# A change to a kernel

A Trainium2 kernel in Tile. Each change is traced through the code before it is run; then its result is given, and at the end why.

## The inputs

From the reference program:

~~~python
D_MODEL = 1024
BATCH = 1
SEQ = 512
DEPTH = 1
DEC_BATCH = 8
DEC_SEQ = 16
PAST_LEN = 1024
CHUNK = 64
A_GROUPS = 4
A_GDIM = 64
A_WIDTH = A_GROUPS * A_GDIM
SGU_LEN = 128
B_HEADS = 4
B_DK = 64
B_DV = 2 * B_DK
B_WIDTH = B_HEADS * B_DV
B_QK = B_HEADS * 2 * B_DK
QBLK = 128
C_HEADS = 4
C_DK = 64
C_DV = 64
C_WIDTH = C_HEADS * C_DV
CONV_W = 4
C_QKV = C_HEADS * (2 * C_DK + C_DV)
D_MIX = A_WIDTH + B_WIDTH + C_WIDTH
P_A = 2 * A_WIDTH
P_B = 2 * B_QK + B_WIDTH
P_C = C_QKV + C_WIDTH + 2 * C_HEADS
P_IN = P_A + P_B + P_C
PEER_HEADS = 8
PEER_NKEYS = 128
PEER_N = PEER_NKEYS * PEER_NKEYS
PEER_DQ = 256
PEER_TOPK = 16
PEER_BLOCK = 512
DN_ALPHA = (2 * DEPTH) ** 0.25
DN_BETA = (8 * DEPTH) ** -0.25
LN_EPS = 1e-5
kernel_name = "hybrid_stream_encoder_step"
_first_inputs = setup_inputs
_narrow_inputs = setup_inputs
~~~

The reference program's inputs, by name, type and shape:

~~~text
x_prompt: float32 [1, 512, 1024]
x_sample: float32 [8, 16, 1024]
cache_k: float32 [1, 8, 1024, 4, 128]
cache_v: float32 [1, 8, 1024, 4, 128]
state_gdn: float32 [1, 8, 4, 64, 64]
state_conv: float32 [1, 8, 3, 768]
c_prompt: float32 [1, 1024]
c_sample: float32 [8, 1024]
w_ada: float32 [1, 1024, 6144]
b_ada: float32 [1, 6144]
w_in: float32 [1, 1024, 3080]
sgu_ln_g: float32 [1, 4, 64]
sgu_ln_b: float32 [1, 4, 64]
sgu_w: float32 [1, 4, 128, 128]
sgu_b: float32 [1, 4, 128]
lam_q1: float32 [1, 64]
lam_k1: float32 [1, 64]
lam_q2: float32 [1, 64]
lam_k2: float32 [1, 64]
diff_norm_g: float32 [1, 128]
conv_w: float32 [1, 4, 768]
gdn_a_log: float32 [1, 4]
gdn_dt_bias: float32 [1, 4]
gdn_norm_g: float32 [1, 64]
w_out: float32 [1, 1024, 1024]
ln1_g: float32 [1, 1024]
ln1_b: float32 [1, 1024]
peer_wq: float32 [1, 1024, 2048]
peer_keys: float32 [1, 8, 2, 128, 128]
expert_u: float32 [1, 16384, 1024]
expert_v: float32 [1, 16384, 1024]
ln2_g: float32 [1, 1024]
ln2_b: float32 [1, 1024]
~~~

## The kernel

This version passes the check below. Parts that the changes do not touch are left out, as marked.

~~~python
import itertools
import math
from contextlib import ExitStack
import numpy as np
import concourse.bacc as bacc
import concourse.bass as bass
import concourse.tile as tile
from concourse import mybir
from concourse.bass_utils import run_bass_kernel_spmd
F32 = mybir.dt.float32
F32R = mybir.dt.float32r
BF16 = mybir.dt.bfloat16
U32 = mybir.dt.uint32
AF = mybir.ActivationFunctionType
ALU = mybir.AluOpType
AX = mybir.AxisListType
PSUM = bass.MemoryType.PSUM
DRAM = bass.MemoryType.DRAM
P = 128
D = 1024
NT = 5
NTOK = 640
NP = 512
NB = 8
TS = 16
PAST = 1024
NK = PAST + TS
ALPHA = 2.0 ** 0.25
EPS = 1e-5
LAM0 = 0.8 - 0.6 * math.exp(-0.3 * 0)
SLOPES = [2.0 ** (-2.0 * (h + 1)) for h in range(4)]
LEVELS = [1, 2, 4, 8, 16, 32]
NEG = -1e30
_C = {}
# ... lines 35 to 37 left out
    cols, parts, at = {}, [], 0
    def put(name, a):
        nonlocal at
        a = np.ascontiguousarray(a, np.float32).reshape(P, -1)
        cols[name] = (at, at + a.shape[1])
        parts.append(a)
        at += a.shape[1]
# ... lines 45 to 48 left out
    sel = np.zeros((P, 9))
# ... lines 50 to 74 left out
        same = (k // c) == (i // c)
# ... lines 76 to 85 left out
CST, COLS, NC_, NM_ = _consts()
def layout(I):
    f = lambda n: np.asarray(I[n])
    c = np.ascontiguousarray
    A = {}
# ... lines 91 to 95 left out
    same = ((r // 32)[:, None] == (i // 32)[None, :]) & ((r % TS)[:, None] == (i % 32)[None, :])
# ... lines 97 to 111 left out
    A["sgub"] = np.concatenate([bs, np.tile(bs[:TS], (NB, 1))], 1)
# ... lines 113 to 127 left out
OUTS = [
# ... lines 129 to 133 left out
]
def lanes(*gens):
    live = [[st, i, g, sc] for i, (g, st, sc) in enumerate(gens)]
    while live:
        live.sort(key=lambda r: (r[0], r[1]))
        r = live[0]
        try:
            c = next(r[2])
            r[0] += (1.0 if c is None else c) * r[3]
        except StopIteration:
            live.pop(0)
def body(tc, I, O, stop=None, dbg=None):
# ... lines 146 to 149 left out
    def T(pool, shape, tag, dt=F32, **kw):
        uid[0] += 1
        return pool.tile(list(shape), dt, tag=tag, name=f"{tag}_{uid[0]}", **kw)
    def pool(st, name, bufs=1, side="left"):
        return st.enter_context(tc.tile_pool(name=name, bufs=bufs, side=side, reuse_waits="tile"))
    def pspool(st, name):
        return st.enter_context(tc.tile_pool(name=name, bufs=1, space=PSUM, reuse_waits="tile"))
    def dump(name, ap, sl=None):
        if name in dbg:
            nc.sync.dma_start(out=dbg[name] if sl is None else dbg[name][sl], in_=ap)
    V, S, G, PE = nc.vector, nc.scalar, nc.gpsimd, nc.tensor
    def mm(out, lhsT, rhs, start=True, stop=True, **kw):
        PE.matmul(out, lhsT=lhsT, rhs=rhs, start=start, stop=stop, **kw)
    cp = pool(es, "cp")
    wk = pool(es, "wk", bufs=2)
    dp = es.enter_context(tc.tile_pool(name="dp", bufs=1, space=DRAM))
# ... lines 166 to 168 left out
    def C(name):
        a, b = COLS[name]
        return cst[:, a:b] if a < NC_ else mask[0][:, a - NC_:b - NC_]
    ident = C("ident")
    def transpose(out, in_):
        PE.transpose(out, in_, ident)
# ... lines 175 to 177 left out
        V.tensor_scalar(out=x, in0=v, scalar1=add, scalar2=None, op0=ALU.add)
        y = T(wk, [P, n], f"rqy{tag}", U32)
        V.tensor_scalar(out=y, in0=x.bitcast(U32), scalar1=1, scalar2=None, op0=ALU.logical_shift_right)
        V.tensor_scalar(out=y, in0=y, scalar1=-1.0, scalar2=1597463007.0, op0=ALU.mult, op1=ALU.add)
# ... lines 182 to 190 left out
    def ln_norm(out, x, tag):
        st = T(wk, [P, 2, 6], tag + "st")
        for h in range(2):
            V.bn_stats(out=st[:, h, :], in_=x[:, h * 512:h * 512 + 512])
        mv = T(wk, [P, 2], tag + "mv")
        V.bn_aggr(out=mv, in_=st)
        rs = T(wk, [P, 1], tag + "rs")
        rsqrt(rs, mv[:, 1:2], EPS, tag)
        V.tensor_scalar(out=out, in0=x, scalar1=mv[:, 0:1], scalar2=rs, op0=ALU.subtract, op1=ALU.mult)
    def split(raw, hi, lo, e_lo):
        S.copy(out=hi, in_=raw)
        e_lo.tensor_tensor(out=lo, in0=raw, in1=hi.bitcast(F32), op=ALU.subtract)
# ... lines 203 to 205 left out
    def tok_out(pair, t):
        return pair[0][t * P:(t + 1) * P, :] if t < 4 else pair[1]
    rw = pool(es, "rw")
# ... lines 209 to 214 left out
    def M(n):
        m_at[0] += n
        assert m_at[0] <= D
        return misc[:, m_at[0] - n:m_at[0]]
# ... lines 219 to 237 left out
    def yc(t, a, b):
        if t == 4:
            return ycs[:, a:b]
        return ya[:, t, a:b] if b <= 256 else ycp[t][:, a - 256:b - 256]
    def vtok(t, a, b):
        return vt[:, t, a:b] if t < 4 else vts.rearrange("p h d -> p (h d)")[:, a:b]
# ... lines 244 to 249 left out
    def xbuf(shape, dt=F32):
        uid[0] += 1
        t = rg.tile([P, D], F32, tag="x", name=f"x_{uid[0]}", bufs=3)
        n = int(np.prod(shape[1:]))
        v = t[0:shape[0], 0:n]
        if len(shape) == 3:
            v = v.rearrange("p (a b) -> p a b", a=shape[1])
        return v
    RAW = 8 * 264
    def load(ap):
        t = T(rg, [P, RAW], "raw", bufs=3)
        v = t[:, 0:ap.shape[1] * ap.shape[2]].rearrange("p (a b) -> p a b", a=ap.shape[1])
        nc.sync.dma_start(out=v, in_=ap)
        return v
# ... lines 264 to 284 left out
    def fbank():
        return T(pp, [P, 512], "fp", bufs=3)
# ... lines 287 to 293 left out
    def ada_mm(pm, w, r):
        for g in range(4):
            mm(pm[32 * g:32 * g + 32, :], cT[:, 4 * r + g, :], w[:, g, :], r == 0, r == 1)
# ... lines 297 to 307 left out
        S.copy(out=ms, in_=pm)
        yield
        pt = fbank()
# ... lines 311 to 316 left out
        V.tensor_scalar(out=modT[:, w4, half * 4:half * 4 + 4, :], in0=src,
                        scalar1=1.0 if which in (1, 4) else 0.0, scalar2=None, op0=ALU.add)
    def tail_off(gens):
        keep = []
        for g in gens:
            try:
                next(g)
                keep.append(g)
            except StopIteration:
                pass
        gens[:] = keep
    pend = []
    def x_tile(t):
        nc.sync.dma_start(out=xns[t], in_=I["x"][t * P:(t + 1) * P, :])
        ln_norm(xns[t], xns[t], "ln")
# ... lines 332 to 350 left out
    def split_w(raw):
        hi = T(rg, [P, RAW], "whi", F32R)
        lo = T(rg, [P, RAW], "wlo", F32R)
        n = raw.shape[1] * raw.shape[2]
        v = [x[:, 0:n].rearrange("p (a b) -> p a b", a=8) for x in (hi, lo)]
        split(raw, v[0], v[1], G)
        return v
    def unit_tok(w, t, n):
        pt = T(pp, [P, 512], "mm", bufs=4)
        r = slice(t * P, (t + 1) * P)
        k = 0
        for a, b in ((hTh, w[0]), (hTl, w[0]), (hTh, w[1])):
            for dc in range(8):
                mm(pt[:, 0:n], a[:, dc, r], b[:, dc, 0:n], k == 0, k == 23)
                k += 1
        return pt
    def unit_feat(w, c0):
        b2 = [T(pp, [P, 512], "mm", bufs=4) for _ in range(2)]
        k = 0
        for a, b in ((w[0], hTh), (w[0], hTl), (w[1], hTh)):
            for dc in range(8):
                for s in range(2):
                    mm(b2[s][:, 0:320], a[:, dc, c0:c0 + P], b[:, dc, 320 * s:320 * s + 320], k == 0, k == 23)
                k += 1
        return b2
    def f_z(pt, t, c):
        S.activation(zs[:, t, :], pt[:, 0:256], AF.Silu)
        V.tensor_copy(out=ab[:, t, :], in_=pt[:, 256:264])
        return
        yield
# ... lines 381 to 384 left out
        S.copy(out=pre[:, 3:323], in_=b2[0][:, 0:320])
        S.copy(out=pre[:, 323:515], in_=b2[1][:, 0:192])
        G.tensor_copy(out=prs[:, :, 0:3], in_=sconv[:, cc])
        S.copy(out=prs[:, :, 3:3 + TS], in_=b2[1][:, 192:320].rearrange("p (b t) -> p b t", b=NB))
        G.tensor_copy(out=tails[:, cc, 0:3], in_=pre[:, NP:NP + 3])
        G.tensor_copy(out=tails[:, cc, 3:27].rearrange("p (b t) -> p b t", b=NB), in_=prs[:, :, TS:TS + 3])
# ... lines 391 to 398 left out
        pt, pu = fbank(), fbank()
        for t in range(NT):
            transpose((pt[:, t * P:(t + 1) * P] if t < 4 else pu[:, 0:P]), cv[:, t * P:(t + 1) * P])
        V.tensor_copy(out=qkv[:, 0:4, cc * P:(cc + 1) * P], in_=pt.rearrange("p (t c) -> p t c", t=4))
        S.copy(out=qkv[:, 4, cc * P:(cc + 1) * P], in_=pu[:, 0:P])
    def f_u(pt, t, c):
        S.activation(yc(t, 0, 256), pt[:, 0:256], AF.Gelu_apprx_tanh)
        return
        yield
# ... lines 408 to 421 left out
        V.tensor_tensor(out=vg, in0=vg, in1=lng, op=ALU.mult)
        V.tensor_tensor(out=vg, in0=vg, in1=lnb, op=ALU.add)
# ... lines 424 to 434 left out
    def f_k(pt, t, c):
        kt = T(rg, [P, 256], "kt", bufs=3)
        S.copy(out=kt, in_=pt[:, 0:256])
        nc.scalar.dma_start(out=tok_out(nk_out, t)[:, 256 * c:256 * c + 256], in_=kt)
        yield
        pk = fbank()
        for h in range(2):
            transpose(pk[:, h * P:(h + 1) * P], kt[:, h * P:(h + 1) * P])
        dst = kT[:, 2 * c:2 * c + 2, t * P:(t + 1) * P] if t < 4 else kTs[:, 2 * c:2 * c + 2, :]
        V.tensor_copy(out=dst, in_=pk[:, 0:256].rearrange("p (h t) -> p h t", h=2))
    def f_v(pt, t, c):
        dst = vtok(t, 256 * c, 256 * c + 256)
        S.copy(out=dst, in_=pt[:, 0:256])
        nc.scalar.dma_start(out=tok_out(nv_out, t)[:, 256 * c:256 * c + 256], in_=dst)
        return
        yield
    def f_q(b2, h):
        S.activation(qT[:, h, 0:320], b2[0][:, 0:320], AF.Copy, scale=0.125)
        V.tensor_scalar(out=qT[:, h, 320:512], in0=b2[1][:, 0:192], scalar1=0.125, scalar2=None, op0=ALU.mult)
        V.tensor_scalar(out=qTs[:, h, :], in0=b2[1][:, 192:320], scalar1=0.125, scalar2=None, op0=ALU.mult)
        return
        yield
# ... lines 457 to 461 left out
    def fetch(i):
        if i < len(jobs):
            if jobs[i] == "ada":
                loaded[i] = [load(I["wada"][na[0], r]) for r in range(2)]
                na[0] += 1
            else:
                loaded[i] = load(I["w_z"] if jobs[i][0] == "z" else I["w_a"][jobs[i][0]])
    def prep(i):
        while i < len(jobs) and jobs[i] == "ada":
            i += 1
        if i < len(jobs) and i not in ready:
            ready[i] = split_w(loaded.pop(i))
# ... lines 474 to 479 left out
    def h_tile(t):
        hm = xbuf([P, 8, P])
        modulate(hm, xns[t], t, 0, 1, fbank)
        r = slice(t * P, (t + 1) * P)
        split(hm, hTh[:, :, r], hTl[:, :, r], V)
# ... lines 485 to 489 left out
        def bc4(ap):
            return ap.unsqueeze(1).to_broadcast([P, NT, 4])
# ... lines 492 to 494 left out
        V.tensor_tensor(out=xa, in0=ab[:, :, 0:4], in1=bc4(dtb), op=ALU.add)
        V.tensor_scalar(out=xm, in0=xa, scalar1=-1.0, scalar2=None, op0=ALU.mult)
        V.tensor_tensor(out=xm, in0=xm, in1=xa, op=ALU.max)
        S.activation(xe, xm, AF.Exp, scale=-1.0)
        V.tensor_scalar(out=xm, in0=xe, scalar1=2.0, scalar2=None, op0=ALU.add)
        V.reciprocal(out=xm, in_=xm)
        V.tensor_tensor(out=xe, in0=xe, in1=xm, op=ALU.mult)
        V.tensor_tensor(out=xm, in0=xe, in1=xe, op=ALU.mult)
        pol = T(wk, [P, NT, 4], "pol", bufs=1)
        V.tensor_scalar(out=pol, in0=xm, scalar1=1.0 / 17.0, scalar2=None, op0=ALU.mult)
        for q in (15, 13, 11, 9, 7, 5, 3):
            V.scalar_tensor_tensor(out=pol, in0=pol, scalar=1.0 / q, in1=xm, op0=ALU.add, op1=ALU.mult)
        V.scalar_tensor_tensor(out=pol, in0=pol, scalar=1.0, in1=xe, op0=ALU.add, op1=ALU.mult)
        V.tensor_scalar(out=xa, in0=xa, scalar1=0.0, scalar2=None, op0=ALU.max)
        V.scalar_tensor_tensor(out=xa, in0=pol, scalar=2.0, in1=xa, op0=ALU.mult, op1=ALU.add)
        ea = T(wk, [P, 4], "ea", bufs=1)
        S.activation(ea, alog, AF.Exp)
        V.tensor_scalar(out=ea, in0=ea, scalar1=-1.0, scalar2=None, op0=ALU.mult)
        V.tensor_tensor(out=g_all, in0=xa, in1=bc4(ea), op=ALU.mult)
        S.activation(beta, ab[:, :, 4:8], AF.Exp, scale=-1.0)
        V.tensor_scalar(out=beta, in0=beta, scalar1=1.0, scalar2=None, op0=ALU.add)
        V.reciprocal(out=beta, in_=beta)
        lq = T(wk, [P, 2, 64], "lq", bufs=1)
        V.tensor_tensor(out=lq, in0=small[:, 512:640].rearrange("p (a d) -> p a d", a=2),
                        in1=small[:, 640:768].rearrange("p (a d) -> p a d", a=2), op=ALU.mult)
        l2 = T(wk, [P, 2], "l2", bufs=1)
        V.tensor_reduce(out=l2, in_=lq, axis=AX.X, op=ALU.add)
        S.activation(l2, l2, AF.Exp)
        V.tensor_tensor(out=nlam, in0=l2[:, 1:2], in1=l2[:, 0:1], op=ALU.subtract)
        V.tensor_scalar(out=nlam, in0=nlam, scalar1=-LAM0, scalar2=None, op0=ALU.add)
        V.tensor_scalar(out=dng8, in0=dng, scalar1=1.0 - LAM0, scalar2=None, op0=ALU.mult)
# ... lines 526 to 567 left out
        pt = fbank()
        for k in range(3):
            transpose(pt[0:27, k * P:(k + 1) * P], tails[:, 3 * hf + k, :])
        V.tensor_copy(out=tl[:, hf * 384:hf * 384 + 384], in_=pt[0:27, 0:384])
# ... lines 572 to 578 left out
    ac = pool(es, "ac")
# ... lines 580 to 591 left out
    def attn_norm(pl, t, osb, sq):
        V.tensor_tensor(out=sq, in0=osb, in1=osb, op=ALU.mult)
        ss = T(wk, [P, 4], "oss")
        V.tensor_reduce(out=ss, in_=sq.rearrange("p (h d) -> p h d", h=4), axis=AX.X, op=ALU.add)
        V.tensor_scalar(out=ss, in0=ss, scalar1=1.0 / 128.0, scalar2=None, op0=ALU.mult)
        rs = T(wk, [P, 4], "ors")
        rsqrt(rs, ss, EPS, "at")
        for h in range(4):
            V.scalar_tensor_tensor(out=yc(t, 256 + h * P, 256 + (h + 1) * P), in0=osb[:, h * P:(h + 1) * P], scalar=rs[:, h:h + 1],
                                   in1=dng8, op0=ALU.mult, op1=ALU.mult)
    def attn_prompt(t, L):
        n = (t + 1) * P
        def bank():
            return T(pb, [P, 512], f"a{L}", bufs=2)
# ... lines 606 to 638 left out
    def h3(ap):
        return ap.rearrange("p (h d) -> p h d", d=64)
    def bch(ap, n=4):
        return ap.unsqueeze(2).to_broadcast([P, n, 64])
    def f4(x):
        return x.rearrange("p h i -> p (h i)")
    state_at = [0]
    def gdn(t, L):
        smp = t == 4
        A_, B_ = (C("A16"), C("B16")) if smp else (C("A64"), C("B64"))
        cm, nch = (C("cm16"), NB) if smp else (C("cm64"), 2)
        g, be = g_all[:, t, :], beta[:, t, :]
        def bank():
            return T(pb, [P, 512], f"g{L}", bufs=2)
        def W4(tag):
            return T(gp, [P, 4, P], tag + str(L))
        def W2(tag):
            return T(gp, [P, 256], tag + str(L))
        qk = qkv[:, t, 0:512]
        sq = f4(W4("S1"))
        V.tensor_tensor(out=sq, in0=qk, in1=qk, op=ALU.mult)
        ss = T(wk, [P, 8], f"gss{L}")
        V.tensor_reduce(out=ss, in_=h3(sq), axis=AX.X, op=ALU.add)
        rs = T(wk, [P, 8], f"grs{L}")
        rsqrt(rs, ss, 1e-6, f"g{L}")
        V.tensor_scalar(out=rs[:, 0:4], in0=rs[:, 0:4], scalar1=0.125, scalar2=None, op0=ALU.mult)
        V.tensor_tensor(out=h3(qk), in0=h3(qk), in1=bch(rs, 8), op=ALU.mult)
# ... lines 666 to 670 left out
        V.tensor_tensor(out=bg, in0=B_.unsqueeze(1).to_broadcast([P, 4, P]), in1=g.unsqueeze(2).to_broadcast([P, 4, P]), op=ALU.mult)
        kb = W2("h1")
        V.tensor_tensor(out=h3(kb), in0=h3(kn), in1=bch(be), op=ALU.mult)
        vb = W2("h3")
        G.tensor_tensor(out=h3(vb), in0=h3(vv), in1=bch(be), op=ALU.mult)
        yield 1
        pg = bank()
# ... lines 678 to 688 left out
        G.tensor_tensor(out=gam, in0=gam, in1=A_.unsqueeze(1).to_broadcast([P, 4, P]), op=ALU.mult)
        kbg, kd, qg = W2("h2"), W2("h4"), W2("h5")
        V.tensor_tensor(out=h3(qg), in0=h3(qn), in1=bch(egc), op=ALU.mult)
# ... lines 692 to 734 left out
        def ct_for(i):
            if i < len(levels):
                cts[i] = W4("S2" if i % 2 else "S1")
                G.tensor_tensor(out=cts[i], in0=mt, in1=C(f"L{levels[i]}").unsqueeze(1).to_broadcast([P, 4, P]), op=ALU.mult)
# ... lines 739 to 801 left out
        else:
# ... lines 803 to 821 left out
            for p in range(2):
                vms = []
                for par in range(2):
                    h = 2 * p + par
                    vm = W4("S2" if par else "S3")
                    G.tensor_tensor(out=h3(f4(vm)), in0=vn[:, h * 64:(h + 1) * 64].unsqueeze(1).to_broadcast([P, NB, 64]),
                                    in1=cm.unsqueeze(2).to_broadcast([P, NB, 64]), op=ALU.mult)
                    vms.append(vm)
                for par in range(2):
                    q = slice(64 * par, 64 * par + 64)
                    V.tensor_tensor(out=ssm[q, p], in0=ssm[q, p], in1=egl[q, :, 2 * p + par].unsqueeze(2).to_broadcast([64, NB, 64]), op=ALU.mult)
                yield 0.1
                pst = bank()
# ... lines 835 to 844 left out
        zg = W2("h3")
        G.tensor_tensor(out=h3(zg), in0=h3(zs[:, t, :]), in1=gng.unsqueeze(1).to_broadcast([P, 4, 64]), op=ALU.mult)
        sq = f4(W4("S1"))
        V.tensor_tensor(out=sq[:, 0:256], in0=o, in1=o, op=ALU.mult)
        s4 = T(wk, [P, 4], f"gos{L}")
# ... lines 850 to 856 left out
    def chain(*gens):
        for g in gens:
            yield from g
    lanes((chain(gdn(0, 0), gdn(2, 0)), 0, 1 / 55.0), (chain(gdn(4, 1), gdn(1, 1), gdn(3, 1)), 0.02, 1 / 75.0),
          (chain(attn_prompt(3, 0), attn_prompt(0, 0)), 0.05, 1 / 22.0), (chain(attn_prompt(2, 1), attn_prompt(1, 1)), 0.05, 1 / 22.0))
    for p in range(2):
# ... lines 863 to 876 left out
    dn = pool(es, "dn")
    h2h = T(dn, [P, 8, NP], "h2h", F32R)
    h2l = T(dn, [P, 8, NP], "h2l", F32R)
    h2s = T(dn, [P, D], "h2s")
    pc = pspool(es, "psc")
    def bank(tag):
        return T(pc, [P, 512], tag, bufs={"mm": 2, "sa": 3, "tp": 2, "so": 1}[tag])
    def lnp_load(pl, k, tag):
        t = T(pl, [P, D], tag, bufs=1)
        nc.scalar.dma_start(out=t, in_=I["lnp"][k:k + 1, :].partition_broadcast(P).rearrange("p a n -> p (a n)"))
        return t
    def gate_rows(pl, which, sm, tag):
        g = T(pl, [P, D], tag, bufs=1)
        for hf in range(2):
            pg = bank("tp")
            mm(pg, C(sm), gm[(which, hf)])
            S.copy(out=g[:, hf * 512:hf * 512 + 512], in_=pg)
        return g
    class Out:
        def __init__(self, st, side, name, tiles):
            self.p = pool(st, name, bufs=len(tiles), side=side)
            self.tiles = tiles
            self.rr = {}
        def rows(self):
            self.g1, self.b1 = (lnp_load(self.p, k, f"lnp{k}") for k in range(2))
        def gate(self):
            self.gt = gate_rows(self.p, 2, "selp" if self.tiles[0] < 4 else "sels", "gate1")
        def product(self, ts, tags):
            wo = []
            for cc in range(8):
                w = T(self.p, [P, D], "wo", bufs=4)
                nc.sync.dma_start(out=w, in_=I["w_out"][cc])
                wo.append(w)
            yT, xt = {}, {}
            for t in ts:
                xt[t] = T(self.p, [P, D], "xt")
                nc.sync.dma_start(out=xt[t], in_=I["x"][t * P:(t + 1) * P, :])
            for t in ts:
                yT[t] = T(self.p, [P, 8, P], "yT")
                for hf in range(2):
                    pt = bank("tp")
                    for k in range(4):
                        c0 = (4 * hf + k) * P
# ... lines 920 to 927 left out
            for t in ts:
                rr = T(self.p, [P, D], "rr")
                for hf in range(2):
                    V.tensor_tensor(out=rr[:, hf * 512:hf * 512 + 512], in0=py[t][hf],
                                    in1=self.gt[:, hf * 512:hf * 512 + 512], op=ALU.mult)
                self.rr[t] = (rr, xt[t])
            yield 6.8 * len(ts)
        def norms(self, t):
            rr, xt = self.rr[t]
            V.scalar_tensor_tensor(out=rr, in0=xt, scalar=ALPHA, in1=rr, op0=ALU.mult, op1=ALU.add)
            ln_norm(rr, rr, "ln")
            V.tensor_tensor(out=rr, in0=rr, in1=self.g1, op=ALU.mult)
            V.tensor_tensor(out=xt, in0=rr, in1=self.b1, op=ALU.add)
            nc.scalar.dma_start(out=x1d[t * P:(t + 1) * P, :], in_=xt)
            ln_norm(rr, xt, "ln")
        def feat(self, t, hm):
            modulate(hm, self.rr[t][0], t, 2, 3, lambda: bank("tp"))
    b2 = ExitStack()
    sp = pool(b2, "sp")
# ... lines 947 to 957 left out
    als = T(sp, [P, NK], "als")
    nc.scalar.dma_start(out=als, in_=I["alib"][:, 4 * NP:])
    osm = T(sp, [P, 512], "osm")
    def attn_sample():
        ck, cv = {}, {}
        def fetch_k(b):
            for h in range(4):
                ck[b, h] = T(ac, [P, PAST], "acc", bufs=4)
                nc.sync.dma_start(out=ck[b, h], in_=I["ckT"][b, h])
        def fetch_v(b):
            for c in range(4):
                cv[b, c] = T(sp, [P, 2, 512], "cv", bufs=3)
                nc.sync.dma_start(out=cv[b, c], in_=I["cv"][b, c])
            vn = T(sp, [TS, 512], "vnk")
            nc.sync.dma_start(out=vn, in_=vtok(4, 0, 512)[b * TS:(b + 1) * TS, :])
            cv[b] = vn
        def scores(b):
            pss = [bank("sa") for _ in range(3)]
            for h in range(4):
                ql = qbd[:, b, h].rearrange("p m t -> p (m t)")
# ... lines 978 to 982 left out
            for c, (a, e) in enumerate(((0, 512), (512, 1024), (1024, NK))):
                V.tensor_tensor_reduce(out=s[:, a:e], in0=pss[c][:, 0:e - a], in1=als[:, a:e], scale=1.0, scalar=NEG,
                                       op0=ALU.add, op1=ALU.max, accum_out=mx[:, c:c + 1])
            nm = T(wk, [P, 2], "nms")
# ... lines 987 to 995 left out
        def weights(s, cb):
            aT = T(sp, [P, 9, P], "aT")
            for c0 in (0, 4):
                pa = bank("sa")
                for c in range(4):
                    mm(pa[:, c * P:(c + 1) * P], s[:, (c0 + c) * P:(c0 + c + 1) * P], cb)
                S.copy(out=aT[:, c0:c0 + 4, :].rearrange("p c k -> p (c k)"), in_=pa)
            pa = bank("sa")
            mm(pa[0:TS, 0:P], s[:, PAST:NK], cb)
            S.copy(out=aT[0:TS, 8, :], in_=pa[0:TS, 0:P])
            return aT
# ... lines 1007 to 1034 left out
    def h2_tile(t):
        hm = T(oc.p, [P, 8, P], "hm", bufs=1)
        oc.feat(t, hm)
        r = slice(t * P, (t + 1) * P)
        split(hm, h2h[:, :, r], h2l[:, :, r], G)
    def c_prompt():
        yield from oc.product([0, 1], ["mm", "sa"])
        nxt = oc.product([2, 3], ["mm", "sa"])
        oc.norms(0)
        yield next(nxt)
# ... lines 1045 to 1059 left out
    def late(g, n):
        for k, c in enumerate(g):
            yield c
    lanes((c_prompt(), 0, 1.0), (gen_s, 52.0, 1.0)) if False else None
    cg = c_prompt()
    for _ in range(5):
        next(cg)
    lanes((cg, 0, 1.0), (itertools.islice(gen_s, 4), 6, 1.0))
    cx.close()
    rx.close()
# ... lines 1070 to 1073 left out
    gx = ExitStack()
    gq = pool(gx, "gq", side="right")
    scs = T(gq, [P, 16, P], "scs")
    gates = T(gq, [P, 4, P], "gates")
    i1f = T(gq, [P, 4, P], "i1f")
    i2f = T(gq, [P, 4, P], "i2f")
    iob = T(gq, [P, 16, 8], "iob", BF16)
    dx = ExitStack()
    qp = pool(dx, "qp", bufs=2, side="right")
    keysT = T(qp, [P, 16, P], "keysT", bufs=1)
    nc.sync.dma_start(out=keysT, in_=I["keysT"])
    V.tensor_copy(out=iob, in_=C("iota")[:, 0:16].unsqueeze(2).to_broadcast([P, 16, 8]))
    LOW = -3.0e38
    def top16(pl, vals, idx, src, n, tag):
        V.max(out=vals[:, 0:8], in_=src)
        V.max_index(out=idx[:, 0:8], in_max=vals[:, 0:8], in_values=src)
        rest = T(pl, [P, n], tag, bufs=2)
        V.match_replace(out=rest, in_to_replace=vals[:, 0:8], in_values=src, imm_value=LOW)
        V.max(out=vals[:, 8:16], in_=rest)
        V.max_index(out=idx[:, 8:16], in_max=vals[:, 8:16], in_values=rest)
    class Select:
        def __init__(self, pl, nt, eq):
            self.p, self.nt, self.eq = pl, nt, eq
            self.tib = T(pl, [P, nt, 2, 16, 8], "tib", BF16, bufs=1)
            self.bs = T(pl, [P, nt, 8, 16], "bs", bufs=1)
            self.bc = T(pl, [P, nt, 8, 16], "bc", U32, bufs=1)
        def half(self, k, sc):
            if k == 0:
                self.tv = T(self.p, [P, self.nt, 2, 16], "tv", bufs=2)
                self.ti = T(self.p, [P, self.nt, 2, 16], "ti", U32, bufs=2)
            for t in range(self.nt):
                top16(self.p, self.tv[:, t, k, :], self.ti[:, t, k, :], sc(t), P, "rest1")
                yield t
        def best(self, h):
            nt, tv = self.nt, self.tv
            V.tensor_copy(out=self.tib[:, :, :, :, h], in_=self.ti)
            cand = T(self.p, [P, nt, 80], "cand", bufs=1)
            for dst, a, b in ((cand[:, :, 0:16], tv[:, :, 0, 0:1].to_broadcast([P, nt, 16]), tv[:, :, 1, :]),
                              (cand[:, :, 72:80], tv[:, :, 0, 8:16], tv[:, :, 1, 0:1].to_broadcast([P, nt, 8]))):
                V.tensor_tensor(out=dst, in0=a, in1=b, op=ALU.add)
            V.tensor_tensor(out=cand[:, :, 16:72].rearrange("p t (a b) -> p t a b", a=7),
                            in0=tv[:, :, 0, 1:8].unsqueeze(3).to_broadcast([P, nt, 7, 8]),
                            in1=tv[:, :, 1, 0:8].unsqueeze(2).to_broadcast([P, nt, 7, 8]), op=ALU.add)
            for t in range(nt):
                top16(self.p, self.bs[:, t, h, :], self.bc[:, t, h, :], cand[:, t, :], 80, "rest2")
                yield t
        def decode(self, t, gate_o, i1_o, i2_o):
            bs, bc = self.bs[:, t], self.bc[:, t]
            e = T(self.p, [P, 8, 16], "e", bufs=1)
            V.tensor_tensor(out=e, in0=bs, in1=bs[:, :, 0:1].to_broadcast([P, 8, 16]), op=ALU.subtract)
            S.activation(e, e, AF.Exp)
            es_ = T(self.p, [P, 8], "es", bufs=1)
            V.tensor_reduce(out=es_, in_=e, axis=AX.X, op=ALU.add)
            V.reciprocal(out=es_, in_=es_)
            V.tensor_tensor(out=gate_o.rearrange("p (s h) -> p h s", h=8), in0=e,
                            in1=es_.unsqueeze(2).to_broadcast([P, 8, 16]), op=ALU.mult)
            ku = T(self.p, [P, 8, 16], "ku", U32, bufs=1)
            V.tensor_scalar(out=ku, in0=bc, scalar1=3, scalar2=None, op0=ALU.logical_shift_right)
            kf = T(self.p, [P, P], "kf", bufs=1)
            pf = T(self.p, [P, P], "pf", bufs=1)
            sh = lambda x: x.rearrange("p (s h) -> p h s", h=8)
            V.tensor_copy(out=sh(kf), in_=ku)
            V.tensor_copy(out=sh(pf), in_=bc)
            ab_ = T(self.p, [P, 2, P], "abk", BF16, bufs=1)
            x = T(self.p, [P, P], "xk", bufs=1)
            y = T(self.p, [P, P], "yk", bufs=1)
            V.tensor_scalar(out=x, in0=kf, scalar1=1.0, scalar2=-1.0, op0=ALU.max, op1=ALU.add)
            V.tensor_scalar(out=y, in0=pf, scalar1=-72.0, scalar2=0.0, op0=ALU.add, op1=ALU.max)
            V.tensor_tensor(out=ab_[:, 0, :], in0=x, in1=y, op=ALU.add)
            V.tensor_scalar(out=x, in0=kf, scalar1=2.0, scalar2=-8.0, op0=ALU.is_ge, op1=ALU.mult)
            V.tensor_tensor(out=x, in0=x, in1=kf, op=ALU.mult)
            V.tensor_tensor(out=x, in0=x, in1=pf, op=ALU.add)
            V.scalar_tensor_tensor(out=ab_[:, 1, :], in0=pf, scalar=72.0, in1=x, op0=ALU.is_lt, op1=ALU.mult)
            yield
            for k, dst in enumerate((i1_o, i2_o)):
                eq = self.eq()
                V.tensor_tensor(out=eq, in0=ab_[:, k, :].rearrange("p (s h) -> p s h", h=8).unsqueeze(2).to_broadcast([P, 16, 16, 8]),
                                in1=iob.unsqueeze(1).to_broadcast([P, 16, 16, 8]), op=ALU.is_equal)
                V.tensor_tensor(out=eq, in0=eq, in1=self.tib[:, t, k].unsqueeze(1).to_broadcast([P, 16, 16, 8]), op=ALU.mult)
                for n in (8, 4, 2):
                    V.tensor_tensor(out=eq[:, :, 0:n, :], in0=eq[:, :, 0:n, :], in1=eq[:, :, n:2 * n, :], op=ALU.add)
                V.tensor_tensor(out=dst.rearrange("p (s h) -> p s h", h=8), in0=eq[:, :, 0, :], in1=eq[:, :, 1, :], op=ALU.add)
                yield
    sel = Select(qp, 4, lambda: T(qp, [P, 16, 16, 8], "eq", BF16, bufs=1))
    def wq_load(j, n):
        w = T(qp, [P, 8, P], "wqr", bufs=2)
        nc.sync.dma_start(out=w, in_=I["wq"][j])
        return w
    def d_prompt():
        nextw = wq_load(0, 0)
        pend = None
        for j in range(17):
            if j < 16:
# ... lines 1167 to 1174 left out
                for a, b in ((wh, h2h), (wh, h2l), (wl, h2h)):
                    for dc in range(8):
                        mm(pp_, a[:, dc, :], b[:, dc, :], k == 0, k == 23)
                        k += 1
                qt = T(qp, [P, NP], "qt")
                S.copy(out=qt, in_=pp_)
                yield 5.1
            if pend is not None:
                jj, q0 = pend
                pt = bank("tp")
                for t in range(4):
                    mm(pt[:, t * P:(t + 1) * P], q0[:, t * P:(t + 1) * P], keysT[:, jj, :])
                sc = T(qp, [P, 4, P], "sc")
                S.copy(out=sc.rearrange("p t k -> p (t k)"), in_=pt)
                for _ in sel.half(jj % 2, lambda t: sc[:, t, :]):
                    pass
                if jj % 2:
                    for _ in sel.best(jj // 2):
                        pass
                yield 0.9
            pend = (j, qt)
    h2T = T(qp, [P, 8, P], "h2T", bufs=1)
    def c_sample():
# ... lines 1198 to 1201 left out
        yield 1.7
        yield from oc2.product([4], ["sa"])
        oc2.norms(4)
        yield 10
        oc2.feat(4, h2T)
        yield 1.7
        for hf in range(2):
            pt = bank("sa")
            for k in range(4):
                transpose(pt[:, k * P:(k + 1) * P], h2T[:, 4 * hf + k, :])
# ... lines 1212 to 1214 left out
    def tail_sample():
        yield from gen_s
        b2.close()
        yield from c_sample()
    lanes((d_prompt(), 0, 1 / 96.0), (tail_sample(), 0, 1 / 85.0))
    def d_sample():
        for j in range(16):
            w = wq_load(j, 1)
            pq = bank("sa")
            for dc in range(8):
                mm(pq[:, 0:P], w[:, dc, :], h2T[:, dc, :], dc == 0, dc == 7)
            qt = T(qp, [P, P], "qts")
            S.copy(out=qt, in_=pq[:, 0:P])
            yield 1.7
            pt = bank("sa")
            mm(pt[:, 0:P], qt, keysT[:, j, :])
            S.copy(out=scs[:, j, :], in_=pt[:, 0:P])
            yield 0.2
    def d_decode():
        for t in range(4):
            for _ in sel.decode(t, gates[:, t, :], i1f[:, t, :], i2f[:, t, :]):
                yield 7
    lanes((d_sample(), 0, 1.0), (d_decode(), 0, 1.0))
    if stop == "k":
        for k, v in (("gates", gates), ("i1f", i1f), ("i2f", i2f)):
            dump(k, v, (slice(None), slice(0, 4)))
        dump("h2T", h2T, (slice(None), slice(None), slice(512, 640)))
        dump("scs", scs)
        dx.close(); gx.close(); es.close(); return
    dx.close()
    NG = 32
    gd_ = T(dp, [NG, P, 16, 4, 32], "gdense")
    eu = pool(es, "eu")
    def u_load(n):
        w = T(eu, [P, 8, P], "ur", bufs=2)
        nc.sync.dma_start(out=w, in_=I["uT"][n])
        return w
    def u_split(w):
        hi = T(eu, [P, 8, P], "uh", F32R, bufs=2)
        lo = T(eu, [P, 8, P], "ul", F32R, bufs=2)
        split(w, hi, lo, G)
        return hi, lo
    def u_block(n, u, ga):
        pa = bank("mm")
        k = 0
        for a, b in ((u[0], h2h), (u[0], h2l), (u[1], h2h)):
            for dc in range(8):
                mm(pa, a[:, dc, :], b[:, dc, :], k == 0, k == 23)
                k += 1
        S.activation(ga, pa, AF.Gelu_apprx_tanh)
    uls, uhs, gas = {}, {}, {}
    PRE = 5
    pre = [T(ac, [P, 2, NP], "acc", bufs=4) for _ in range(3)]
    def prefill():
        uls[0] = u_load(0)
        uls[1] = u_load(1)
        uhs[0] = u_split(uls[0])
        yield 5
        for n in range(PRE):
            uls[n + 2] = u_load(n + 2)
            uhs[n + 1] = u_split(uls[n + 1])
            gas[n] = pre[n // 2][:, n % 2, :]
            u_block(n, uhs[n], gas[n])
            yield 5
    tx = ExitStack()
    tp = pool(tx, "tp", bufs=2, side="right")
    def table():
        for t in range(4):
            pt = bank("tp")
            for k, src in enumerate((i1f, i2f, gates)):
                transpose(pt[:, k * P:(k + 1) * P], src[:, t, :])
            sm = T(tp, [P, 3, P], "slots")
            S.copy(out=sm.rearrange("p k t -> p (k t)"), in_=pt[:, 0:384])
            iot = C("iota").unsqueeze(1).to_broadcast([P, 4, P])
            def slot(k, c):
                return sm[:, k, c:c + 4].unsqueeze(2).to_broadcast([P, 4, P])
            for c in range(4):
                stg = T(tp, [P, P, 32], "stg")
                for n0 in range(0, 32, 4):
                    col = 32 * c + n0
                    o1 = T(tp, [P, 4, P], "o1", bufs=4)
                    o2 = T(tp, [P, 4, P], "o2", bufs=4)
                    V.tensor_tensor(out=o1, in0=iot, in1=slot(0, col), op=ALU.is_equal)
                    G.tensor_tensor(out=o1, in0=o1, in1=slot(2, col), op=ALU.mult)
                    V.tensor_tensor(out=o2, in0=iot, in1=slot(1, col), op=ALU.is_equal)
                    pg = bank("sa")
                    for n in range(4):
                        mm(pg[:, n * P:(n + 1) * P], o2[:, n, :], o1[:, n, :])
                    S.copy(out=stg[:, :, n0:n0 + 4].rearrange("p i n -> p n i"), in_=pg.rearrange("p (n i) -> p n i", n=4))
                    yield 1
                nc.sync.dma_start(out=gd_[:, :, 4 * t + c].rearrange("g e i n -> e g (i n)"),
                                  in_=stg.rearrange("p (g i) n -> p g (i n)", g=NG))
    lanes((table(), 0, 1 / 128.0), (prefill(), 0, 1 / 31.0))
    tx.close()
    ex = ExitStack()
    ep = pool(ex, "ep", side="right")
    facc = T(rw, [P, D], "ycs")
    gs4 = T(gq, [P, 4, P], "gates")
    gs, act_s = gs4[:, 0, :], gs4[:, 1, :]
    ids = T(ep, [P, P], "ids", U32)
    V.memset(facc, 0.0)
    def gather(tab, s):
        r = T(rw, [P, D], "rows", bufs=3)
        G.indirect_dma_start(out=r, out_offset=None, in_=tab, in_offset=bass.IndirectOffsetOnAxis(ap=ids[:, s:s + 1], axis=0))
        return r
    def sample_select():
        sel = Select(ep, 1, lambda: T(ep, [P, 16, 16, 8], "vr", BF16, bufs=2))
        for h in range(8):
            for k in range(2):
                for _ in sel.half(k, lambda t: scs[:, 2 * h + k, :]):
                    yield
            for _ in sel.best(h):
                yield
        i1s, i2s = (T(gq, [P, 4, P], n)[:, 0, :] for n in ("i1f", "i2f"))
        for _ in sel.decode(0, gs, i1s, i2s):
            yield
        V.scalar_tensor_tensor(out=i1s, in0=i1s, scalar=128.0, in1=i2s, op0=ALU.mult, op1=ALU.add)
        V.tensor_copy(out=ids, in_=i1s)
    fetched = []
    nslot = [0]
    def issue(to):
        while nslot[0] < min(to, 2 * P):
            k, s = divmod(nslot[0], P)
            fetched.append((k, s, gather(I["v"] if k else I["u"], s)))
            nslot[0] += 1
    def consume():
        for k, s, r in fetched:
            if k == 0:
                V.tensor_tensor_reduce(out=r, in0=r, in1=h2s, scale=1.0, scalar=0.0, op0=ALU.mult, op1=ALU.add,
                                       accum_out=act_s[:, s:s + 1])
                if s == P - 1:
                    S.activation(act_s, act_s, AF.Gelu_apprx_tanh)
                    V.tensor_tensor(out=act_s, in0=act_s, in1=gs, op=ALU.mult)
            else:
                V.scalar_tensor_tensor(out=facc, in0=r, scalar=act_s[:, s:s + 1], in1=facc, op0=ALU.mult, op1=ALU.add)
        fetched.clear()
    def v_load(n):
        w = T(ep, [P, D], "vr", bufs=2)
        nc.sync.dma_start(out=w, in_=I["v"][n * P:(n + 1) * P, :])
        return w
    def v_split(w):
        hi = T(ep, [P, D], "vh", F32R, bufs=5)
        lo = T(ep, [P, D], "vl", F32R, bufs=5)
        split(w, hi, lo, V)
        return hi, lo
    ws, vls, vs = {}, {}, {}
    gts = {}
    def gt_load(g):
        gts[g] = T(rw, [P, 16, 4, 32], "gt")
        nc.sync.dma_start(out=gts[g], in_=gd_[g])
    def gate_block(n):
        ga = gas.pop(n)
        V.tensor_tensor(out=ga.rearrange("p (c n) -> p c n", c=16), in0=ga.rearrange("p (c n) -> p c n", c=16),
                        in1=gts[n // 4][:, :, n % 4, :], op=ALU.mult)
        wh = T(ep, [P, NP], "wh", F32R, bufs=5)
        wl = T(ep, [P, NP], "wl", F32R, bufs=5)
        split(ga, wh, wl, V)
        ws[n] = (wh, wl)
    NBLK = 128
    obanks = itertools.cycle(["sa", "tp", "sa", "tp", "sa", "so"])
    acc = []
    def out_group(g, after=None):
        first = g == 0
        if first:
            acc.extend(T(ac, [P, D], "acc", bufs=4) for _ in range(4))
        for t in range(4):
            for hf in range(2):
                po = bank(next(obanks))
                k = 0
                for n in range(4 * g, 4 * g + 4):
                    for a, b in ((0, 0), (0, 1), (1, 0)):
                        mm(po, ws[n][a][:, t * P:(t + 1) * P], vs[n][b][:, hf * 512:hf * 512 + 512], k == 0, k == 11)
                        k += 1
                dst = acc[t][:, hf * 512:hf * 512 + 512]
                if first:
                    S.copy(out=dst, in_=po)
                    continue
                if after is not None:
                    V.tensor_tensor(out=po, in0=po, in1=fin["p"][:, hf * 512:hf * 512 + 512], op=ALU.mult)
                V.tensor_tensor(out=dst, in0=dst, in1=po, op=ALU.add)
            if after is not None:
                after(t)
    gt_load(0)
    vls[0] = v_load(0)
    vls[1] = v_load(1)
    ssel = sample_select()
    S0, S1 = 16, 124
    def v_step(n):
        if n + 1 < NBLK and n + 1 not in vls:
            vls[n + 1] = v_load(n + 1)
        vs[n] = v_split(vls.pop(n))
    def u_step(n, withv=1):
        if n + 2 < NBLK:
            uls[n + 2] = u_load(n + 2)
        if n + 1 < NBLK:
            uhs[n + 1] = u_split(uls.pop(n + 1))
        if withv:
            v_step(n)
        gas[n] = T(ep, [P, NP], "ga", bufs=2)
        u_block(n, uhs.pop(n), gas[n])
    mx_ = ExitStack()
    mx_.enter_context(tc.manual_schedule())
    for n in range(4):
        gate_block(n)
        v_step(n)
    gt_load(1)
    gate_block(4)
    v_step(4)
    u_step(PRE, 0)
    out_group(0)
    gate_block(PRE)
    v_step(PRE)
    def base(t):
        f = acc[t] if t < 4 else facc
        xt = fin["x"][t % 2]
        for h in range(2):
            nc.sync.dma_start(out=xt[h], in_=x1d[t * P:(t + 1) * P, h * 512:h * 512 + 512])
        V.tensor_tensor(out=f, in0=f, in1=fin["p" if t < 4 else "s"], op=ALU.mult)
        for h in range(2):
            r = slice(h * 512, h * 512 + 512)
            V.scalar_tensor_tensor(out=f[:, r], in0=xt[h], scalar=ALPHA, in1=f[:, r], op0=ALU.mult, op1=ALU.add)
    def final_a(t):
        f = acc[t] if t < 4 else facc
        st = T(wk, [P, 2, 6], "fst")
# ... lines 1439 to 1446 left out
        for h in range(2):
            r = slice(h * 512, h * 512 + 512)
            S.activation(f[:, r], f[:, r], AF.Identity, bias=nb, scale=rs)
    def final_b(t, engines):
        f = acc[t] if t < 4 else facc
        dst = y_p.rearrange("a t d -> (a t) d")[t * P:(t + 1) * P, :] if t < 4 else y_s.rearrange("b t d -> (b t) d")
        for h, e in enumerate(engines):
            r = slice(h * 512, h * 512 + 512)
            e.tensor_tensor(out=f[:, r], in0=f[:, r], in1=fin["g"][:, r], op=ALU.mult)
            e.tensor_tensor(out=f[:, r], in0=f[:, r], in1=fin["b"][:, r], op=ALU.add)
            nc.sync.dma_start(out=dst[:, r], in_=f[:, r])
    def final(t):
        final_a(t)
        final_b(t, (G, V) if t == 3 else (G, G))
    fin = {}
    def final_rows():
        gt2 = T(gq, [P, 2, D], "scs")
        fin["p"], fin["s"] = gt2[:, 0, :], gt2[:, 1, :]
        xr = T(rw, [P, D], "rows", bufs=3)
        fin["x"] = [[xr[:, 0:512], xr[:, 512:1024]], [T(gq, [P, 512], n) for n in ("i1f", "i2f")]]
        for k, n in ((2, "g"), (3, "b")):
            fin[n] = T(rw, [P, D], "rows", bufs=3)
            nc.sync.dma_start(out=fin[n], in_=I["lnp"][k:k + 1, :].partition_broadcast(P).rearrange("p a n -> p (a n)"))
        for n, sm in (("p", "selp"), ("s", "sels")):
            for hf in range(2):
                pg = bank(next(obanks))
                mm(pg, C(sm), gm[(5, hf)])
                S.copy(out=fin[n][:, hf * 512:hf * 512 + 512], in_=pg)
    for n in range(PRE + 1, NBLK):
        consume()
        u_step(n)
        gate_block(n)
        if n < S0:
            for _ in itertools.islice(ssel, 4 if n < 12 else 1):
                pass
        if n % 4 == 0:
            out_group(n // 4 - 1)
        if n % 4 == 3 and n + 1 < NBLK:
            gt_load(n // 4 + 1)
        if n >= S0:
            issue(int(2 * P * min(1.0, (n + 1 - S0) / (S1 - S0))))
        if n == NBLK - 4:
            final_rows()
            base(4)
        if n == NBLK - 3:
            base(1)
            base(0)
        if n == NBLK - 2:
            base(3)
    base(2)
    final_a(4)
    final_b(4, (G, G))
    out_group(NG - 1, final)
    mx_.close()
    ex.close()
    gx.close()
    es.close()
def kernel(**inputs):
    A = layout(inputs)
    nc = bacc.Bacc("TRN2", target_bir_lowering=False, num_devices=1)
    arrays, I = {}, {}
    for n, a in A.items():
        arrays[f"in_{n}_dram"] = a
        I[n] = nc.dram_tensor(f"in_{n}_dram", a.shape, mybir.dt.from_np(a.dtype), kind="ExternalInput").ap()
    O = [nc.dram_tensor(f"out_{i}_dram", s, F32, kind="ExternalOutput").ap() for i, (_, s) in enumerate(OUTS)]
    with tile.TileContext(nc) as tc:
        body(tc, I, O)
    r = run_bass_kernel_spmd(nc, [arrays], core_ids=[0])
    return tuple(r.results[0][f"out_{i}_dram"] for i in range(len(OUTS)))
~~~

## The check

Each version is built for the chip and then run in the instruction-level simulator with its race detector on. The run must end, and the outputs must be finite and agree with the reference within bounds. A version can fail by a data race, a semaphore race, a deadlock, NaN or inf, wrong values, a read of memory that it has not written, or a refusal by the build. The simulator fills memory that was never written with NaN and refuses most reads of bytes that still belong to an earlier tile. Tile gives a tile its slot at its first write; tiles of one tag take their slots in the order in which the code first writes them, while other ready work may be reordered; a deadlock over slots is found when the kernel is built.

## Change 1, to the kernel above

~~~diff
--- before.py
+++ after.py
@@ -1276,35 +1276,53 @@
             gas[n] = pre[n // 2][:, n % 2, :]
             u_block(n, uhs[n], gas[n])
             yield 5
+    gts = {}
+    def gt_load(g):
+        gts[g] = T(rw, [P, 16, 4, 32], "gt")
+        nc.sync.dma_start(out=gts[g], in_=gd_[g])
     tx = ExitStack()
     tp = pool(tx, "tp", bufs=2, side="right")
+    iob8 = T(tp, [P, P, 8], "iob8", BF16, bufs=1)
+    V.tensor_copy(out=iob8, in_=C("iota").unsqueeze(2).to_broadcast([P, P, 8]))
+    POOLS = (6, 5, 6, 5)
     def table():
         for t in range(4):
             pt = bank("tp")
             for k, src in enumerate((i1f, i2f, gates)):
                 transpose(pt[:, k * P:(k + 1) * P], src[:, t, :])
-            sm = T(tp, [P, 3, P], "slots")
-            S.copy(out=sm.rearrange("p k t -> p (k t)"), in_=pt[:, 0:384])
-            iot = C("iota").unsqueeze(1).to_broadcast([P, 4, P])
-            def slot(k, c):
-                return sm[:, k, c:c + 4].unsqueeze(2).to_broadcast([P, 4, P])
+            sm = T(tp, [P, 2, P], "slots")
+            i1b = T(tp, [P, P], "i1b", BF16)
+            S.copy(out=i1b, in_=pt[:, 0:P])
+            S.copy(out=sm.rearrange("p k t -> p (k t)"), in_=pt[:, P:384])
+            iot = C("iota").unsqueeze(1).to_broadcast([P, 8, P])
+            def slot(k, c, n):
+                return sm[:, k, c:c + n].unsqueeze(2).to_broadcast([P, n, P])
             for c in range(4):
                 stg = T(tp, [P, P, 32], "stg")
-                for n0 in range(0, 32, 4):
+                for n0 in range(0, 32, 8):
                     col = 32 * c + n0
-                    o1 = T(tp, [P, 4, P], "o1", bufs=4)
-                    o2 = T(tp, [P, 4, P], "o2", bufs=4)
-                    V.tensor_tensor(out=o1, in0=iot, in1=slot(0, col), op=ALU.is_equal)
-                    G.tensor_tensor(out=o1, in0=o1, in1=slot(2, col), op=ALU.mult)
-                    V.tensor_tensor(out=o2, in0=iot, in1=slot(1, col), op=ALU.is_equal)
-                    pg = bank("sa")
-                    for n in range(4):
-                        mm(pg[:, n * P:(n + 1) * P], o2[:, n, :], o1[:, n, :])
-                    S.copy(out=stg[:, :, n0:n0 + 4].rearrange("p i n -> p n i"), in_=pg.rearrange("p (n i) -> p n i", n=4))
+                    ob = T(tp, [P, P, 8], "ob", BF16, bufs=2)
+                    o1 = T(tp, [P, 8, P], "o1", bufs=3)
+                    o2 = T(tp, [P, 8, P], "o2", bufs=3)
+                    V.tensor_tensor(out=ob, in0=iob8, in1=i1b[:, col:col + 8].unsqueeze(1).to_broadcast([P, P, 8]), op=ALU.is_equal)
+                    obn = ob.rearrange("p e n -> p n e")
+                    m = POOLS[(col // 8) % 4]
+                    G.tensor_tensor(out=o1[:, 0:m, :], in0=obn[:, 0:m, :], in1=slot(1, col, m), op=ALU.mult)
+                    for n in range(m, 8):
+                        S.activation(o1[:, n, :], obn[:, n, :], AF.Copy, scale=sm[:, 1, col + n:col + n + 1])
+                    V.tensor_tensor(out=o2, in0=iot, in1=slot(0, col, 8), op=ALU.is_equal)
+                    for q in range(0, 8, 4):
+                        pg = bank("sa")
+                        for n in range(4):
+                            mm(pg[:, n * P:(n + 1) * P], o2[:, q + n, :], o1[:, q + n, :])
+                        S.copy(out=stg[:, :, n0 + q:n0 + q + 4].rearrange("p i n -> p n i"), in_=pg.rearrange("p (n i) -> p n i", n=4))
                     yield 1
-                nc.sync.dma_start(out=gd_[:, :, 4 * t + c].rearrange("g e i n -> e g (i n)"),
-                                  in_=stg.rearrange("p (g i) n -> p g (i n)", g=NG))
-    lanes((table(), 0, 1 / 128.0), (prefill(), 0, 1 / 31.0))
+                for g0, g1 in ((0, 4), (4, NG)) if t == 3 and c == 3 else ((0, NG),):
+                    nc.sync.dma_start(out=gd_[g0:g1, :, 4 * t + c].rearrange("g e i n -> e g (i n)"),
+                                      in_=stg[:, 4 * g0:4 * g1, :].rearrange("p (g i) n -> p g (i n)", g=g1 - g0))
+                    if g1 == 4:
+                        gt_load(0)
+    lanes((table(), 0, 1 / 64.0), (prefill(), 0, 1 / 31.0))
     tx.close()
     ex = ExitStack()
     ep = pool(ex, "ep", side="right")
@@ -1325,7 +1343,7 @@
                     yield
             for _ in sel.best(h):
                 yield
-        i1s, i2s = (T(gq, [P, 4, P], n)[:, 0, :] for n in ("i1f", "i2f"))
+        i1s, i2s = (T(gq, [P, NP], n)[:, 0:P] for n in ("i1f", "i2f"))
         for _ in sel.decode(0, gs, i1s, i2s):
             yield
         V.scalar_tensor_tensor(out=i1s, in0=i1s, scalar=128.0, in1=i2s, op0=ALU.mult, op1=ALU.add)
@@ -1358,10 +1376,6 @@
         split(w, hi, lo, V)
         return hi, lo
     ws, vls, vs = {}, {}, {}
-    gts = {}
-    def gt_load(g):
-        gts[g] = T(rw, [P, 16, 4, 32], "gt")
-        nc.sync.dma_start(out=gts[g], in_=gd_[g])
     def gate_block(n):
         ga = gas.pop(n)
         V.tensor_tensor(out=ga.rearrange("p (c n) -> p c n", c=16), in0=ga.rearrange("p (c n) -> p c n", c=16),
@@ -1394,11 +1408,10 @@
                 V.tensor_tensor(out=dst, in0=dst, in1=po, op=ALU.add)
             if after is not None:
                 after(t)
-    gt_load(0)
     vls[0] = v_load(0)
     vls[1] = v_load(1)
     ssel = sample_select()
-    S0, S1 = 16, 124
+    S0, S1 = 24, 124
     def v_step(n):
         if n + 1 < NBLK and n + 1 not in vls:
             vls[n + 1] = v_load(n + 1)
@@ -1410,20 +1423,31 @@
             uhs[n + 1] = u_split(uls.pop(n + 1))
         if withv:
             v_step(n)
-        gas[n] = T(ep, [P, NP], "ga", bufs=2)
+        gas[n] = T(ep, [P, NP], "ga", bufs=2) if n > PRE + 1 else T(gq, [P, NP], ("i1f", "i2f")[n - PRE])
         u_block(n, uhs.pop(n), gas[n])
     mx_ = ExitStack()
     mx_.enter_context(tc.manual_schedule())
-    for n in range(4):
+    AHEAD = 4
+    u_step(5, 0)
+    v_step(0)
+    u_step(6, 0)
+    v_step(1)
+    v_step(2)
+    u_step(7, 0)
+    v_step(3)
+    gate_block(0)
+    gate_block(1)
+    u_step(8, 0)
+    gate_block(2)
+    gate_block(3)
+    gt_load(1)
+    out_group(0)
+    for n in range(4, PRE + AHEAD):
+        v_step(n)
         gate_block(n)
-        v_step(n)
-    gt_load(1)
-    gate_block(4)
-    v_step(4)
-    u_step(PRE, 0)
-    out_group(0)
-    gate_block(PRE)
-    v_step(PRE)
+        if n == 7:
+            gt_load(2)
+    out_group(1)
     def base(t):
         f = acc[t] if t < 4 else facc
         xt = fin["x"][t % 2]
@@ -1472,14 +1496,14 @@
                 pg = bank(next(obanks))
                 mm(pg, C(sm), gm[(5, hf)])
                 S.copy(out=fin[n][:, hf * 512:hf * 512 + 512], in_=pg)
-    for n in range(PRE + 1, NBLK):
+    for n in range(PRE + AHEAD, NBLK):
         consume()
         u_step(n)
         gate_block(n)
         if n < S0:
-            for _ in itertools.islice(ssel, 4 if n < 12 else 1):
+            for _ in itertools.islice(ssel, 2):
                 pass
-        if n % 4 == 0:
+        if n % 4 == 0 and n > 8:
             out_group(n // 4 - 1)
         if n % 4 == 3 and n + 1 < NBLK:
             gt_load(n // 4 + 1)
~~~

### Trace

1. The diff, in order.
 - `gts`/`gt_load` move up to before `table()`; tag `gt` in `rw`.
 - New `iob8` (BF16 [P,P,8]) in `tp`.
 - `table()`: `slots` shrinks to two rows (i2f, gates). New `i1b`, and new `ob` (BF16, 2 slots). `o1`/`o2` become [P,8,P] with 3 slots. The gate multiply is split between GpSimd and ScalarE, and each trip uses two `sa` banks.
 - The last `gd_` store is split at group 4, with `gt_load(0)` in between.
 - `i1s`/`i2s` become [P,NP] tiles of the same tags.
 - `S0` becomes 24.
 - `gas[5]` and `gas[6]` move to `gq` tags `i1f`/`i2f`.
 - The prologue under `manual_schedule` is rewritten. The main loop starts at 9, takes two `ssel` steps per trip, and skips `out_group` at n = 8 or below.

2. Are the roles in the table kept? Before, `o2` (lhsT) was the one-hot of i2, and `o1` (rhs) the one-hot of i1 times the gate. Now `i1b` is `pt[:, 0:P]`, that is i1f. `sm` row 0 is `pt[:, P:256]`, i2f, and row 1 is gates. `ob` compares `iob8` with `i1b`; `o1` multiplies by `slot(1, ...)`, the gate; `o2` compares with `slot(0, ...)`, i2f. Values 0 to 127 are exact in BF16. The product is the same.

3. Is all of `o1` written? With m = 6, GpSimd writes rows 0 to 5 and ScalarE rows 6 and 7. With m = 5 it is 0 to 4 and 5 to 7. The operands are SBUF tiles, so GpSimd touches no PSUM. The ScalarE scale is a [P,1] slice, and the Trainium skill allows per-partition pointer scales on an ACTIVATE. Eight tokens go through q = 0 and 4, four matmuls of 128 columns per 2 KiB bank, and `stg[:, :, n0 + q:n0 + q + 4]` covers the 32 columns. This closes.

4. Space in `tp`: 2048 (iob8) + 2048 (slots) + 512 (i1b) + 32768 (stg) + 4096 (ob) + 12288 + 12288 = 66048 bytes, against 52224 before. `ep`, opened on the same side after `tx.close()`, already needs 40960 for vh/vl, 20480 for wh/wl, 8192 for vr and 4096 for ga, 73728 before its small tiles. `tp` therefore stays below a size that fits in the same place.

5. Does `gt_load(0)` read bytes not yet stored? At t = 3, c = 3 the first store covers `gd_[0:4, :, 15]`; the 15 earlier stores covered all groups. `gd_[0]` is complete in code order, and Tile orders the overlapping DRAM tile accesses. `gt_load(1)` also reads inside 0:4. `gt` has one slot: `gt_load(1)` follows `gate_block(3)`, and `gt_load(2)` follows `gate_block(7)`. Closed.

6. `ssel` at two steps per trip: eight heads give 24 yields, spent at n = 9 to 20. At n = 21 come the decode preparation and the first `eq`; at n = 22 the second `eq`, then `ids`. So each trip takes at most one `vr` tile beside the live `vls[n + 1]`. `issue` begins at n = 24, after `ids`. The `i1f` slot passes from `gas[5]` (2048 bytes, as before) to `i1s` after `gate_block(5)`. Closed.

7. The `vh` and `wh` tags have 5 slots. `v_step(0)` to `v_step(3)` take four and `v_step(4)` takes the fifth. `v_step(5)` needs tile 0's slot, which `out_group(0)` has read earlier in the code. At `out_group(1)` tiles 4 to 8 are live, exactly five. `ga`: `gas[7]` and `gas[8]` fill the two slots, and `gate_block(7)` and `gate_block(8)` free them before `u_step(9)`. `uh`: `u_step(6)` splits block 7 into block 5's slot, already used by `u_block(5)`. No cycle among these.

8. The `acc` tag: `pre = [T(ac, [P, 2, NP], "acc", bufs=4) for _ in range(3)]`. By `gas[n] = pre[n // 2][:, n % 2, :]`, `pre[0]` holds blocks 0 and 1, `pre[1]` holds 2 and 3, and `pre[2]` holds block 4. One of the four slots is free. `out_group(0)` runs `acc.extend(T(ac, [P, D], "acc", bufs=4) for _ in range(4))` and first-writes each tile with `S.copy(out=dst, in_=po)`. Each tile is 4096 bytes, one slot apiece. So `acc[0]` to `acc[3]` need all four slots, `pre[2]`'s included. Is `pre[2]` released by then?

9. In the passing code `gate_block(4)` stands before `out_group(0)`, so all three `pre` tiles are finished. In the new prologue only `gate_block(0)` to `gate_block(3)` precede it. `gate_block(4)` is the first trip of `for n in range(4, PRE + AHEAD)`, after `out_group(0)`. That call is the last reader of `pre[2]`: VectorE multiplies in place, then `split(ga, wh, wl, V)` issues `S.copy(out=hi, in_=raw)` on ScalarE and a subtract on VectorE.

10. The engine order: `tc.manual_schedule()` is entered before this prologue, so instructions keep the order in which they are written. Slots go in order of first write: three of the `acc` tiles get the free slot and those of `pre[0]` and `pre[1]`. The fourth, `acc[3]`, is first written by a ScalarE copy at t = 3, hf = 0, and has to wait for `pre[2]`. The release of `pre[2]` needs the ScalarE copy in `gate_block(4)`, which sits behind that very copy on ScalarE's queue, strict FIFO as the Trainium skill's TensorE page states. Neither can go first. Could another slot serve? Every printed use of the tag has `bufs=4`, and no `acc` tile is freed before the end.

11. Does anything lift `gate_block(4)` ahead? Its operands `gas[4]` and `gts[1]` could be ready, but nothing in the manual section lets its ScalarE copy pass the earlier one.

12. Forecast: the table rewrite, the split store and the other tags hold up. The slot cycle between `acc[3]` and `pre[2]` does not depend on timing, and is met while the kernel is scheduled at build. The version is expected to fail by deadlock.

Verdict before the run: it deadlocks (chance of passing: 4 in 100).

### Result

The version deadlocked.

~~~text
DeadlockException: Deadlock detected!
Tile vr_1982_9634 (needed by I-9635, InstDMACopy from kernel.py::1371) is waiting for a slot of tag 'vr' of pool 'ep' (bufs=2); all of that tag's slots are held by vr_1948_9446, vr_1977_9623.
Tile acc_1968_9510 (needed by I-9608, InstTensorCopy from kernel.py::1404) is waiting for a slot of tag 'acc' of pool 'ac' (bufs=4); all of that tag's slots are held by acc_1545_7764, acc_1965_9507, acc_1966_9508, acc_1967_9509.
If the tiles on a line above must be live at the same time, raise bufs= for their tag or give some of them another tag.
  line 1536, in kernel: with tile.TileContext(nc) as tc:
~~~

## Trying a fix

Steps 8 to 10 found this fault: `acc_1545_7764` is `pre[2]`, `acc_1965_9507` to `acc_1967_9509` are `acc[0]` to `acc[2]`, and `acc_1968_9510` is `acc[3]`, awaited at I-9608. The `vr` line follows from that wait. A repair must finish `gate_block(4)` before `out_group(0)`.

~~~diff
--- before.py
+++ after.py
@@ -1442,6 +1442,8 @@
     gate_block(3)
     gt_load(1)
+    gate_block(4)
+    v_step(4)
     out_group(0)
-    for n in range(4, PRE + AHEAD):
+    for n in range(5, PRE + AHEAD):
         v_step(n)
         gate_block(n)
~~~

With `gate_block(4)` written first, every reader of `pre[2]` precedes the first write of `acc[3]`, so the four slots turn over. `gate_block(4)` follows `gt_load(1)`, which supplies `gts[1]`. Blocks 0 to 4 fill the five `vh` and `wh` slots exactly, and block 5 comes after `out_group(0)`. `v_load(5)` takes the slot freed by `v_split` of block 3. What remains is the risk of a fault in the rewritten table that the deadlock hid. Chance of passing: 88 in 100.

The patched version passed the check.

The run confirms that the patch cures the fault for the check; the patched version was not run on a chip. "A repair must finish `gate_block(4)` before `out_group(0)`" is too strong: its copy need only precede the first write of `acc[3]`, and another tag for `pre[2]` is untried. The patch also moves `v_step(4)`; moving `gate_block(4)` alone was not tried.

## Why change 1 failed

The rule that decides the case is that a tile's last reader must be able to run before the write that takes its slot. It comes from the slot count and the written order: under manual scheduling, when both stand on one in-order queue, the reader has to be written first. Before the change, `gate_block(4)` stood ahead of `out_group(0)`, so `pre[2]` was already finished when `acc[3]` needed its slot.

On a chip. The build stops while the instructions are being ordered, so no program exists and nothing reaches a chip.

The trace in hindsight. The forecast was right, and by the right cause. Steps 8 to 10 decided it, and they hold. The recounts agree: 66048 and 52224 bytes for `tp`, 73728 for `ep`, 24 `ssel` yields spent at n = 9 to 20, five live `vh` tiles at `out_group(1)`. The message also names `vr`, which the trace did not foresee as a second waiter. The build stopped first, so the failing result by itself does not test steps 2, 5 and 6; the patched version keeps the table lines and passes.

To carry over. When a prologue under manual scheduling is reordered, list for each tag the tiles still held and check that the last reader of each can run before the first write that needs its slot. Where the two stand on one engine's queue, the reader must be written first; where they do not, check that the reader does not wait for that write through other instructions.
